# A change to a kernel

A Trainium2 kernel in Tile. Each change is traced through the code before it is run; then its result is given, and at the end why.

## The inputs

From the reference program:

~~~python
D_MODEL = 1024
BATCH = 1
SEQ = 256
DEPTH = 2
HEAD_DIM = 64
HEADS_PER_GROUP = D_MODEL // (2 * HEAD_DIM)
ATTN_GROUPS = ((128, 1), (512, 4), (2048, 16))
N_GROUPS = len(ATTN_GROUPS)
N_ATTN_HEADS = N_GROUPS * HEADS_PER_GROUP
GROUP_WIDTH = HEADS_PER_GROUP * HEAD_DIM
ATTN_OUT = GROUP_WIDTH
BLOCK = 128
REL_BUCKETS = 32
REL_MAX_DIST = 2048
NEG = -1e30
SSM_WIDTH = D_MODEL // 2
SSM_GROUP = 16
SSM_GROUPS = SSM_WIDTH // SSM_GROUP
SSM_STATE = 64
DT_MIN = 1e-3
DT_MAX = 1e-1
D_FF = 2816
QKV_COLS = 3 * N_GROUPS * GROUP_WIDTH
IN_COLS = QKV_COLS + SSM_WIDTH + 2 * D_MODEL
N_MOD = 9
EPS = 1e-6
kernel_name = "hybrid_dilated_attn_s5_macaron_adaln"
_drawn_inputs = setup_inputs
def setup_inputs(seed: int = 0) -> dict:
    key = jax.random.key(seed)
    ks = jax.random.split(key, 26)
    f32 = jnp.float32
    def nrm(k, shape, scale):
        return jax.random.normal(k, shape, f32) * scale
    G, P = SSM_GROUPS, SSM_STATE
    return {
        'x': nrm(ks[0], (BATCH, SEQ, D_MODEL), 1.0),
        'c': nrm(ks[1], (BATCH, D_MODEL), 1.0),
        'w_ada': nrm(ks[2], (DEPTH, D_MODEL, N_MOD * D_MODEL), 0.5 * D_MODEL ** -0.5),
        'b_ada': nrm(ks[3], (DEPTH, N_MOD * D_MODEL), 0.02),
        'norm_ffn1': 1.0 + nrm(ks[4], (DEPTH, D_MODEL), 0.05),
        'w_ffn1_in': nrm(ks[5], (DEPTH, D_MODEL, 2 * D_FF), D_MODEL ** -0.5),
        'w_ffn1_out': nrm(ks[6], (DEPTH, D_FF, D_MODEL), D_FF ** -0.5),
        'norm_mix': 1.0 + nrm(ks[7], (DEPTH, D_MODEL), 0.05),
        'w_in': nrm(ks[8], (DEPTH, D_MODEL, IN_COLS), D_MODEL ** -0.5),
        'rel_bias': nrm(ks[9], (REL_BUCKETS, N_ATTN_HEADS), 0.5),
        'lam_re': -0.5 + nrm(ks[10], (DEPTH, G, P), 0.01),
        'lam_im': jnp.tile(math.pi * jnp.arange(P, dtype=f32), (DEPTH, G, 1)),
        'log_dt': jax.random.uniform(ks[11], (DEPTH, G), f32, math.log(DT_MIN), math.log(DT_MAX)),
        'b_re': nrm(ks[12], (DEPTH, G, P, SSM_GROUP), (2 * SSM_GROUP) ** -0.5),
        'b_im': nrm(ks[13], (DEPTH, G, P, SSM_GROUP), (2 * SSM_GROUP) ** -0.5),
        'c_re': nrm(ks[14], (DEPTH, G, SSM_GROUP, P), SSM_STATE ** -0.5),
        'c_im': nrm(ks[15], (DEPTH, G, SSM_GROUP, P), SSM_STATE ** -0.5),
        'd_skip': nrm(ks[16], (DEPTH, G, SSM_GROUP), 1.0),
        'w_glu': nrm(ks[17], (DEPTH, SSM_WIDTH, 2 * D_MODEL), SSM_WIDTH ** -0.5),
        'w_attn_proj': nrm(ks[18], (DEPTH, ATTN_OUT, D_MODEL), ATTN_OUT ** -0.5),
        'w_out': nrm(ks[19], (DEPTH, D_MODEL, D_MODEL), D_MODEL ** -0.5),
        'norm_ffn2': 1.0 + nrm(ks[20], (DEPTH, D_MODEL), 0.05),
        'w_ffn2_in': nrm(ks[21], (DEPTH, D_MODEL, 2 * D_FF), D_MODEL ** -0.5),
        'w_ffn2_out': nrm(ks[22], (DEPTH, D_FF, D_MODEL), D_FF ** -0.5),
        'final_norm': 1.0 + nrm(ks[23], (D_MODEL,), 0.05),
    }
def setup_inputs(seed=0):
    import zlib
    import numpy as np
    out = dict(_drawn_inputs(seed))
    spreads = {}
    factors = {'b_ada': 2.945,
     'norm_ffn1': 5.343,
     'norm_mix': 7.953,
     'rel_bias': 2.725,
     'lam_re': 64.0,
     'lam_im': 56.288,
     'log_dt': 64.0,
     'b_re': 64.0,
     'b_im': 64.0,
     'c_re': 64.0,
     'c_im': 64.0,
     'norm_ffn2': 5.115}
    for name, (base, spread) in spreads.items():
        noise = np.random.default_rng([zlib.crc32(name.encode()), seed]).standard_normal(out[name].shape)
        drawn = base * np.exp(spread * noise) if base else spread * noise
        out[name] = __import__('jax').numpy.asarray(drawn.astype(out[name].dtype))
    for name, factor in factors.items():
        out[name] = (out[name] * factor).astype(out[name].dtype)
    return out
~~~

## The kernel

This version passes the check below. Parts that the changes do not touch are left out, as marked.

~~~python
import math
from contextlib import ExitStack
import numpy as np
import concourse.bass as bass
import concourse.tile as tile
from concourse import mybir
from concourse._compat import with_exitstack
F32 = mybir.dt.float32
F32R = mybir.dt.float32r
I32 = mybir.dt.int32
AF = mybir.ActivationFunctionType
ALU = mybir.AluOpType
E = mybir.EngineType
PSUM = bass.MemoryType.PSUM
DRAM = bass.MemoryType.DRAM
D = 1024
S = 256
L = 2
DFF = 2816
NH = 8
NG = 3
KC = D // 128
FC = DFF // 128
EPS = 1e-6
NEG = -1e30
GROUPS = ((128, 1), (512, 4), (2048, 16))
BLOCKS = ((0, -1), (0, 0), (1, 0), (2, 0), (0, 1))
NB = len(BLOCKS)
RAW = 4
NHB = 7
M0 = 6
X0 = 12, 19, 31, 37
def spread(nw, na):
    o = []
    for i in range(nw):
        o.append("w")
        o += ["a"] * ((i + 1) * na // nw - i * na // nw)
    return o
ADA_IN = (12, None, 12, 12, None, 4)
ADA_OUT = (2, None, 1, 6, None, 0)
ADA_MIX = (None, 10, None, None, 5, None)
BOOT = 8
GPS = 0
MIX0, MIXN = 16, 18
EARLY = 4
SOON = 100
J0 = 2, 0
J2 = 3, 1
NZ = 6
NATIVE = ()
UNITS = 33, 38, 33
def plan_units():
    kinds = []
    for sub in range(3 * L):
        if sub % 3 == 1:
            kinds += ["w"] * MIX0 + spread(MIXN, ADA_MIX[sub]) + ["w"] * (38 - MIX0 - MIXN)
        else:
            n = BOOT // 2 if sub == 0 else 6
            if sub == 0:
                kinds += ["w"] * n + ["a"] * 8
                n = EARLY
                kinds += ["w"] * n
                n += BOOT // 2
            else:
                kinds += ["w"] * n
            kinds += spread(22 - n, ADA_IN[sub]) + spread(8, ADA_OUT[sub]) + ["w"] * 3
    n = {"w": 0, "a": 0}
    order = []
    for k in kinds:
        order.append((k, n[k]))
        n[k] += 1
    return order, n["w"], n["a"]
def ada_chunks(gi):
    o = [(0, 0), (0, 1)] if gi == 0 else [((gi - 1) // 3, 3 * ((gi - 1) % 3) + 2)]
    if 0 < gi < 3 * L:
        o += [(gi // 3, 3 * (gi % 3)), (gi // 3, 3 * (gi % 3) + 1)]
    return o
def permutation():
    i = np.arange(S)
    return 2 * (i % 128) + i // 128
@with_exitstack
def trunk(ctx, tc, xT, cv, par, ssmp, cst, emat, tbl, wada, wpk, bmat, cmat, out):
    nc = tc.nc
    V, A, G, T, SY = nc.vector, nc.scalar, nc.gpsimd, nc.tensor, nc.sync
    order, NW, NA = plan_units()
    base = ctx.enter_context(tc.tile_pool(name="base", bufs=1))
    ring = ctx.enter_context(tc.tile_pool(name="ring", bufs=1))
    pp = ctx.enter_context(tc.tile_pool(name="pp", bufs=8, space=PSUM))
    dr = ctx.enter_context(tc.tile_pool(name="dr", bufs=1, space=DRAM))
    tmp = ctx.enter_context(tc.tile_pool(name="tmp", bufs=2))
    def bank(name):
        return pp.tile([128, 512], F32, tag="ps", name=name)
    pos = {u: i for i, u in enumerate(order)}
    first = [0]
    for sub in range(3 * L):
# ... lines 96 to 101 left out
    def pump(lim=len(order)):
        while state["dma"] < lim and state["dma"] < state["low"] + RAW:
            kind, i = order[state["dma"]]
            t = ring.tile([128, 2048], F32, tag="raw", bufs=RAW, name="raw")
            SY.dma_start(out=t, in_=(wpk if kind == "w" else wada)[i])
            raw[(kind, i)] = t
            state["dma"] += 1
    def finish(u):
        state["done"].add(pos[u])
        while state["low"] in state["done"]:
            state["low"] += 1
        pump()
    def take_ada():
        while state["ada"] >= 8 and state["low"] < len(order) and order[state["low"]][0] == "a":
            ada_unit()
    def split_one(low=None):
        if state["split"] == len(parts):
            return
        if low is None:
            low = V
            if state["gps"]:
                low = G
                state["gps"] -= 1
        i = parts[state["split"]]
        u = ("w", i // 2)
        assert u in raw, (u, state["dma"], state["low"], order[state["low"]])
        src = raw[u][:, (i % 2) * 1024:(i % 2) * 1024 + 1024]
        if 3 <= i < BOOT:
            hi, lo = (boot.tile([128, 8, 128], F32R, name=f"w{n}{i}") for n in ("hi", "lo"))
        else:
            hi = ring.tile([128, 8, 128], F32R, tag="hi", bufs=NHB, name="whi")
            lo = ring.tile([128, 8, 128], F32R, tag="lo", bufs=NHB, name="wlo")
        A.copy(out=hi.rearrange("p a b -> p (a b)"), in_=src)
        low.tensor_sub(out=lo.rearrange("p a b -> p (a b)"), in0=src, in1=hi.rearrange("p a b -> p (a b)"))
        halves[state["split"]] = (hi, lo)
        state["split"] += 1
        if i % 2:
            finish(u)
            del raw[u]
            take_ada()
    def look():
        lim = min(state["half"] + NHB, len(parts))
        while state["split"] < lim and ("w", parts[state["split"]] // 2) in raw:
            split_one()
    def half(ahead=True):
        i = state["half"]
        if ahead:
            look()
        assert i in halves, (i, state["split"], state["dma"], state["low"], order[state["low"]])
        state["half"] += 1
        return halves.pop(i)
    def several(n):
        i = state["half"]
        state["half"] += n
        return [halves.pop(i + j) for j in range(n)]
    cur = [None, 0]
    def wtile():
        if cur[0] is None or cur[1] == 8:
            cur[0], cur[1] = half(), 0
        k = cur[1]
        cur[1] += 1
        return cur[0][0][:, k, :], cur[0][1][:, k, :]
    def mm3(ps, wh, wl, hh, hl, start, stop):
        T.matmul(ps, lhsT=wh, rhs=hl, start=start, stop=False)
        T.matmul(ps, lhsT=wh, rhs=hh, start=False, stop=False)
        T.matmul(ps, lhsT=wl, rhs=hh, start=False, stop=stop)
    cs = base.tile([128, 385], F32, name="cs")
    prm = base.tile([128, 208], F32, name="prm")
    cb = base.tile([128, D], F32, name="cb")
    xt = base.tile([128, KC, S], F32, name="xt")
    xs = [xt[:, k, :] for k in range(KC)]
    prep_ctx = ExitStack()
    prep = prep_ctx.enter_context(tc.tile_pool(name="prep", bufs=1))
    ssp = prep.tile([128, 96], F32, name="ssp")
    A.dma_start(out=cb[0:1], in_=cv)
    SY.dma_start(out=xt, in_=xT)
    pump(1)
    SY.dma_start(out=cs[:, 0:129], in_=cst[:, 0:129])
    pump()
    SY.dma_start(out=prm, in_=par)
    SY.dma_start(out=ssp, in_=ssmp)
    ident = cs[:, 0:128]
    ones = cs[:, 128:129]
    tvec = cs[:, 129:385]
    norms = [prm[:, 8 * i:8 * i + 8] for i in range(7)]
    bada = [prm[:, 56 + 72 * l:56 + 72 * l + 72] for l in range(L)]
    dskip = prm[:, 200:208]
    one = prep.tile([1, 128], F32, name="one")
    V.memset(one, 1.0)
    cpi = base.tile([128, 2], F32, name="cpi")
    for i, v in enumerate((-0.25, math.pi / 2)):
        V.memset(cpi[:, i:i + 1], v)
    mod = {}
    agrp = {"gi": 0, "c": 0, "m": None}
    def ada_unit():
        u = ("a", state["ada"])
# ... lines 198 to 200 left out
        if agrp["c"] == 0:
            agrp["m"] = base.tile([128, 24], F32, name="mods", tag="mods", bufs=3)
        m = agrp["m"]
        for j in range(2):
            c = agrp["c"] if gi else 8 * j + agrp["c"] // 2
            wj = w[:, D * j:D * j + D]
            V.tensor_tensor_reduce(out=wj, in0=wj, in1=cb, scale=1.0, scalar=0.0, op0=ALU.mult, op1=ALU.add,
                                   accum_out=m[:, c:c + 1])
            agrp["c"] += 1
        finish(u)
# ... lines 211 to 220 left out
    def scale_of(sc, norm):
        s = base.tile([128, 8], F32, name="nscale", tag="nscale", bufs=2)
        V.scalar_tensor_tensor(out=s, in0=sc, scalar=1.0, in1=norm, op0=ALU.add, op1=ALU.mult)
        return s
    MU, AD, SU = ALU.mult, ALU.add, ALU.subtract
    def ts(o, i, s1, op0, s2=None, op1=None):
        if op1 is None:
            V.tensor_scalar(out=o, in0=i, scalar1=s1, scalar2=None, op0=op0)
        else:
            V.tensor_scalar(out=o, in0=i, scalar1=s1, scalar2=s2, op0=op0, op1=op1)
    def tt(o, a, b, op):
        V.tensor_tensor(out=o, in0=a, in1=b, op=op)
    def stt(o, a, s, b, op0, op1):
        V.scalar_tensor_tensor(out=o, in0=a, scalar=s, in1=b, op0=op0, op1=op1)
    stat = {}
    def stat_sq(k):
        t = tmp.tile([128, S], F32, name="sq", tag="sqa" if k == 0 else "sh", bufs=1 if k == 0 else 3)
        A.activation(out=t, in_=xs[k], func=AF.Square)
        stat[k] = t
        if k == 0:
            stat["acc"] = t
    def stat_add(k):
        if k > 0:
            V.tensor_tensor(out=stat["acc"], in0=stat["acc"], in1=stat.pop(k), op=ALU.add)
    def soon(fn):
        def run(*args):
            with tc.high_priority(offset=SOON):
                return fn(*args)
        return run
    @soon
    def stat_mm(*more):
        accs = [stat["acc"], *more]
        stat["ps"] = bank("stat")
        for t in range(2):
            for n, acc in enumerate(accs):
                T.matmul(stat["ps"][:, t:t + 1], lhsT=acc[:, 128 * t:128 * t + 128], rhs=ones, start=n == 0,
                         stop=n == len(accs) - 1)
    @soon
    def rstd_start():
        ms, mh = (tmp.tile([128, 2], F32, name=n, tag=n, bufs=1) for n in ("ms", "mh"))
        i0 = tmp.tile([128, 2], I32, name="ri", tag="ri", bufs=1)
        ts(ms, stat["ps"][:, 0:2], 1.0 / D, MU, EPS, AD)
        ts(i0, ms.bitcast(I32), -0.5, MU, 1597463007.0, AD)
        ts(mh, ms, -0.5, MU)
        ys = [i0.bitcast(F32)[:, c:c + 1] for c in range(2)]
        for n in range(3):
            tn = [tmp.tile([128, 1], F32, name="rt", tag="rt", bufs=4) for c in range(2)]
            yn = [tmp.tile([128, 1], F32, name="rn", tag="rn", bufs=4) for c in range(2)]
            for c in range(2):
                stt(tn[c], ys[c], mh[:, c:c + 1], ys[c], MU, MU)
            for c in range(2):
                stt(yn[c], tn[c], 1.5, ys[c], AD, MU)
            ys = yn
        return ys
    @soon
    def rstd_spread(ys):
        ps = bank("rstd")
        for t in range(2):
            T.matmul(ps[:, 128 * t:128 * t + 128], lhsT=ys[t].to_broadcast([128, 128]), rhs=ident,
                     start=True, stop=True)
        return ps[:, :S]
    def split_act(src, hi, lo):
        A.copy(out=hi, in_=src)
        V.tensor_sub(out=lo, in0=src, in1=hi)
    def h_tiles(r, scale, shift, hh, hl):
        def first(k):
            t = tmp.tile([128, S], F32, name="hn", tag="sh", bufs=3)
            if k % 2:
                stt(t, xs[k], scale[:, k:k + 1], r, MU, MU)
            else:
                tt(t, xs[k], r, MU)
            return t
        t = first(0)
        for k in range(KC):
            hh.append(base.tile([128, S], F32R, name=f"hh{k}", tag=f"hh{k}"))
            hl.append(base.tile([128, S], F32R, name=f"hl{k}", tag=f"hl{k}"))
            b = shift[:, k:k + 1]
            if k % 2:
                A.activation(out=hh[k], in_=t, func=AF.Identity, bias=b)
            else:
                A.activation(out=t, in_=t, func=AF.Identity, scale=scale[:, k:k + 1], bias=b)
                A.copy(out=hh[k], in_=t)
            n = first(k + 1) if k + 1 < KC else None
            if k % 2:
                stt(hl[k], t, b, hh[k], AD, SU)
            else:
                tt(hl[k], t, hh[k], SU)
            t = n
            yield
    @soon
    def add_to_x(k, ps, gate):
        V.scalar_tensor_tensor(out=xs[k], in0=ps, scalar=gate[:, k:k + 1], in1=xs[k], op0=ALU.mult, op1=ALU.add)
    NLT = L * 16
    def small(name, n=NLT, dt=F32):
        return base.tile([128, n], dt, name=name)
    MAGIC = 12582912.0
    LN2H = float(np.float32(0.693359375))
    LN2L = math.log(2.0) - 0.693359375
    def gts(o, i, s1, op0, s2=None, op1=None):
        if op1 is None:
            G.tensor_scalar(out=o, in0=i, scalar1=s1, scalar2=None, op0=op0)
        else:
            G.tensor_scalar(out=o, in0=i, scalar1=s1, scalar2=s2, op0=op0, op1=op1)
    def gtt(o, a, b, op):
        G.tensor_tensor(out=o, in0=a, in1=b, op=op)
    def gstt(o, a, s, b, op0, op1):
        t = base.tile([128, NLT], F32, name="gst", tag="gst", bufs=2)
        gts(t, a, s, op0)
        gtt(o, t, b, op1)
    def emit_exp(o, x, pool):
        n = NLT
        k = pool.tile([128, n], F32, name="e0", tag="e0")
        r = pool.tile([128, n], F32, name="e1", tag="e1")
        p = pool.tile([128, n], F32, name="e2", tag="e2")
        ki = pool.tile([128, n], I32, name="e3", tag="e3")
        k2 = pool.tile([128, n], F32, name="e4", tag="e4")
# ... lines 337 to 355 left out
        G.tensor_copy(out=o, in_=p)
    fhi, flo, fsum, mag, fre, fim = (small(n) for n in ("fhi", "flo", "fsum", "mag", "fre", "fim"))
    def ssm_params(pool):
        lre, lim, ldt = ssp[:, 0:32], ssp[:, 32:64], ssp[:, 64:96]
        def tl(nm):
            return pool.tile([128, NLT], F32, name=nm, tag=nm)
# ... lines 362 to 373 left out
        def trunc(v, bits):
            m, e = math.frexp(v)
            return math.ldexp(math.floor(m * 2 ** bits) / 2 ** bits, e)
# ... lines 377 to 420 left out
    wd = dr.tile([NH, NB, 256], F32, name="wd")
    tabd = [[dr.tile([128, 2, S], F32, name=f"tab{l}_{s}") for s in range(16)] for l in range(L)]
    def table_side(l, pool):
        def turns(s):
            c = 16 * l + s
            p = pool.tile([128, S], F32, name="tp", tag="tp", bufs=3)
            q = pool.tile([128, S], F32, name="tq", tag="tq", bufs=2)
            b = pool.tile([128, S], F32, name="tr", tag="tr", bufs=1)
            A.activation(out=p, in_=tvec, func=AF.Copy, scale=fhi[:, c:c + 1])
            A.activation(out=q, in_=tvec, func=AF.Copy, scale=flo[:, c:c + 1])
            gts(b, p, -0.125, AD, MAGIC, AD)
            gts(b, b, MAGIC, SU)
            gtt(p, p, b, SU)
            gtt(p, p, q, AD)
            return p
        ns = {}
        for s in range(18):
            if s < 16:
                ns[s] = turns(s)
                yield
            if s >= 2:
                n = ns.pop(s - 2)
                tab = pool.tile([128, 2, S], F32, name="tb", tag="tb", bufs=2)
                A.activation(out=tab[:, 0], in_=n, func=AF.Abs)
                A.activation(out=tab[:, 1], in_=n, func=AF.Abs, bias=cpi[:, 0:1])
                A.activation(out=tab, in_=tab, func=AF.Sin, scale=-2.0 * math.pi, bias=cpi[:, 1:2])
                G.dma_start(out=tabd[l][s - 2], in_=tab)
                yield
    def gate_of(sub):
        g = base.tile([128, 8], F32, name="gate", tag="gate", bufs=2)
        ts(g, mod[sub + 1][:, 0:8], 0.5, MU)
        return g
    def pre_of(sub):
        m = mod[sub]
        return scale_of(m[:, 16:24], norms[sub]), m[:, 8:16]
    def make_next(sub, pool):
# ... lines 457 to 459 left out
        if sub in NATIVE:
            z = pool.tile([128, KC, S + 2], F32, name="z")
            A.copy(out=z[:, :, S:S + 2], in_=shift.unsqueeze(2).to_broadcast([128, KC, 2]))
            return scale, shift, z
        z = pool.tile([128, KC, 2, S + 2], F32R, name="z")
        sh2 = shift.unsqueeze(2).to_broadcast([128, KC, 2])
        A.copy(out=z[:, :, 0, S:S + 2], in_=sh2)
        tt(z[:, :, 1, S:S + 2], sh2, z[:, :, 0, S:S + 2], SU)
        return scale, shift, z
    def z_act(k, nx):
        def scaled():
            if nx:
                o = nx[2][:, k, 0, :S] if len(nx[2].shape) == 4 else nx[2][:, k, :S]
                A.activation(out=o, in_=xs[k], func=AF.Copy, scale=nx[0][:, k:k + 1])
        if k < KC - 1:
            scaled()
        stat_sq(k)
        if k == KC - 1:
            scaled()
    def z_dve(k, nx):
        stat_add(k)
        if nx and len(nx[2].shape) == 4:
            stt(nx[2][:, k, 1, :S], xs[k], nx[0][:, k:k + 1], nx[2][:, k, 0, :S], MU, SU)
    @soon
    def after_x(k, nx):
        if k > 0:
            z_act(k - 1, nx)
        if k > 1:
            z_dve(k - 2, nx)
        if k == KC - 1:
            z_act(k, nx)
            z_dve(k - 1, nx)
            if nx:
                z_dve(k, nx)
            else:
                stat_mm(stat[k])
        if not nx:
            for j in [k - 1] * (k > 0) + [k] * (k == KC - 1):
                A.activation(out=xs[j], in_=xs[j], func=AF.Copy, scale=norms[6][:, j:j + 1])
    side = []
    def tick():
        while side:
            if side[0] is None:
                side.pop(0)
                break
            try:
                next(side[0])
                break
            except StopIteration:
                side.pop(0)
    def first_block(nx, sj, rj):
        scale, shift, z = nx
        look()
        hs = several(4)
        pss = [bank("b1") for _ in range(4)]
        def mm(j, w, k):
            mm3(pss[j][:, :S + 2], w[0][:, k, :], w[1][:, k, :], z[:, k, 0, :], z[:, k, 1, :], k == 0, k == KC - 1)
        hh, hl = [], []
        def steps(n, splits=0):
            for _ in range(n):
                next(ht, None)
            for _ in range(splits):
                split_one()
        for j in range(4):
            for k in range(5):
                mm(j, hs[j], k)
            if j == sj:
                stat_mm()
                ys = rstd_start()
        for j in range(4):
            for k in range(5, KC):
                mm(j, hs[j], k)
            if j == rj:
                rps = rstd_spread(ys)
                rs = tmp.tile([128, S], F32, name="rs", tag="sqa", bufs=1)
                A.copy(out=rs, in_=rps)
                ht = h_tiles(rs, scale, shift, hh, hl)
                steps(3, 1)
# ... lines 538 to 540 left out
        for j in range(4, NZ):
            pss.append(bank("b1"))
            w = several(1)[0]
            for k in range(KC):
                mm(j, w, k)
            if j == 4:
                state["gps"] = GPS
            split_one()
        return pss, rs, hh, hl
    def first_sublayer():
        params = ssm_params(prep)
        cps = [bank("c") for n in range(2)]
        for n in range(2):
            T.matmul(cps[n], lhsT=one[0:1], rhs=cb[0:1, 512 * n:512 * n + 512], start=True, stop=True)
        xr = boot.tile([128, KC, S], F32, name="xr")
        for k in range(KC):
            A.activation(out=xr[:, k, :], in_=xs[k], func=AF.Square)
            if k % 2:
                tt(xr[:, k, :], xr[:, k - 1, :], xr[:, k, :], AD)
            if k == 3 or k == 7:
                tt(xr[:, k, :], xr[:, k - 2, :], xr[:, k, :], AD)
        stat["acc"] = boot.tile([128, S], F32, name="sq")
        tt(stat["acc"], xr[:, 3, :], xr[:, 7, :], AD)
        stat_mm()
        split_one()
        split_one()
        eb = boot.tile([33, NB, 256], F32, name="eb")
        tb = boot.tile([33, 24], F32, name="tb")
        SY.dma_start(out=eb, in_=emat)
        SY.dma_start(out=tb, in_=tbl)
        ys = rstd_start()
        for n in range(2):
            A.activation(out=cb[:, 512 * n:512 * n + 512], in_=cps[n], func=AF.Silu)
        split_one()
        split_one()
        ps = rstd_spread(ys)
        r = boot.tile([128, S], F32, name="r0")
        A.copy(out=r, in_=ps)
        for k in range(4):
            gtt(xr[:, k, :], xs[k], r, MU)
        for k in range(4, KC):
            tt(xr[:, k, :], xs[k], r, MU)
            if k % 2:
                split_one()
        for i in range(6, BOOT):
            split_one()
        v = boot.tile([NH, NB, 256], F32, name="vsb")
        vps = [bank("vps") for _ in range(0, NB, 2)]
        for b, (g, d) in enumerate(BLOCKS):
            T.matmul(vps[b // 2][:NH, b % 2 * 256:b % 2 * 256 + 256], lhsT=tb[:, NH * g:NH * g + NH], rhs=eb[:, b, :],
                     start=True, stop=True)
        b1, sc, sh = (boot.tile([128, 8], F32, name=n) for n in ("b1", "sc", "sh"))
        stt(b1, bada[0][:, 8:16], 1.0, norms[0], AD, MU)
        hs = several(BOOT)
        pss = [bank("b1") for _ in range(BOOT)]
        hh, hl, late = [], [], []
        def low():
            if late:
                hl.append(base.tile([128, S], F32R, name=f"hl{len(hl)}", tag=f"hl{len(hl)}"))
                tt(hl[-1], late.pop(0), hh[len(hl) - 1], SU)
        def mms(k):
            for j in range(BOOT):
                T.matmul(pss[j][:, :S], lhsT=hs[j][0][:, k, :], rhs=hh[k], start=k == 0, stop=False)
                T.matmul(pss[j][:, :S], lhsT=hs[j][1][:, k, :], rhs=hh[k], start=False, stop=False)
            for j in range(BOOT):
                T.matmul(pss[j][:, :S], lhsT=hs[j][0][:, k, :], rhs=hl[k], start=False, stop=k == KC - 1)
        for k in range(KC):
            m = ada_unit()
            low()
            if k:
                mms(k - 1)
            A.activation(out=sc[:, k:k + 1], in_=m[:, 8 + k:9 + k], func=AF.Identity, scale=norms[0][:, k:k + 1],
                         bias=b1[:, k:k + 1])
            A.activation(out=sh[:, k:k + 1], in_=m[:, k:k + 1], func=AF.Identity, bias=bada[0][:, k:k + 1])
            t = boot.tile([128, S], F32, name="hb", tag="hb", bufs=2)
            a = base.tile([128, S], F32R, name=f"hh{k}", tag=f"hh{k}")
            A.activation(out=t, in_=xr[:, k, :], func=AF.Identity, scale=sc[:, k:k + 1], bias=sh[:, k:k + 1])
            A.copy(out=a, in_=t)
            hh.append(a)
            late.append(t)
            if k == 0:
                for b in range(0, NB, 2):
                    n = min(NB - b, 2)
                    A.copy(out=v[:, b:b + n, :], in_=vps[b // 2][:NH, :256 * n].rearrange("p (b c) -> p b c", c=256))
        low()
        for n in params:
            pass
        G.dma_start(out=wd, in_=v)
        SY.dma_start(out=cs[:, 129:385], in_=cst[:, 129:385])
        mms(KC - 1)
        split_one()
        split_one()
        return pss, hh, hl
    def backwards(t):
        e = t[:, 127:128]
        return bass.AP(tensor=e.tensor, offset=e.offset, ap=[list(e.ap[0]), [128, 2], [-1, 128]])
    def in_time(t):
        return t.rearrange("p (m k) -> p k m", k=2)
    def first_out(ps, rs):
        t = tmp.tile([128, S], F32, name="fo", tag="sh", bufs=3)
        b = tmp.tile([128, 1], F32, name="fb", tag="fb", bufs=4)
        tt(t, ps[:, :S], rs, MU)
        V.tensor_copy(out=b, in_=ps[:, S:S + 1])
        return t, b
    boot_ctx = ExitStack()
    boot = boot_ctx.enter_context(tc.tile_pool(name="boot", bufs=1))
    def ffn_sub(sub, nx, close):
        if nx is None:
            with tc.manual_schedule():
                pss, hh, hl = first_sublayer()
            rs = None
        else:
            with tc.manual_schedule(engines={E.PE}):
                pss, rs, hh, hl = first_block(nx, *(J2 if sub % 3 == 2 else J0))
        close()
        fctx = ExitStack()
        fp = fctx.enter_context(tc.tile_pool(name=f"ffn{sub}", bufs=1, reuse_waits="tile"))
        if sub in (0, 2):
            side.extend([None] * (21 if sub == 0 else 8) + [table_side(sub // 2, fp)])
        ah, al = [], []
        def flat(t):
            return t.rearrange("p a b -> p (a b)")
        def column(q, j, ahead):
            if pss:
                return pss.pop(0), rs is not None
            ps = bank("pc") if q is None else q
            wh, wl = half(ahead)
            for k in range(KC):
                mm3(ps[:, j * S:j * S + S], wh[:, k, :], wl[:, k, :], hh[k], hl[k], k == 0, k == KC - 1)
            return ps[:, j * S:j * S + S], False
        for p in range(FC // 2):
            sl = fp.tile([128, 2, S], F32, name="sl", tag="sl", bufs=2)
            mu = fp.tile([128, 2, S], F32, name="mu", tag="mu", bufs=2)
            a = fp.tile([128, 2, S], F32R, name=f"ah{p}")
            b = fp.tile([128, 2, S], F32R, name=f"al{p}")
            for g in range(2):
                q = None if len(pss) > 1 else bank("pc")
                whole = not pss
                for j in range(2):
                    ps, rough = column(q, j, p < FC // 2 - 1 or g == 0)
                    if rough:
                        t, c = first_out(ps, rs)
                        if g == 0:
                            A.activation(out=sl[:, j], in_=t, func=AF.Silu, bias=c)
                        else:
                            stt(mu[:, j], t, c, sl[:, j], AD, MU)
                    elif not whole:
                        if g == 0:
                            A.activation(out=sl[:, j], in_=ps[:, :S], func=AF.Silu)
                        else:
                            V.tensor_mul(out=mu[:, j], in0=sl[:, j], in1=ps[:, :S])
                if whole:
                    if g == 0:
                        A.activation(out=flat(sl), in_=q, func=AF.Silu)
                    else:
                        V.tensor_mul(out=flat(mu), in0=flat(sl), in1=q)
                tick()
            tick()
            split_act(flat(mu), flat(a), flat(b))
            ah += [a[:, 0], a[:, 1]]
            al += [b[:, 0], b[:, 1]]
        gate = gate_of(sub)
        nxt = make_next(sub + 1, fp)
        for d in range(KC):
            ps = bank("fo")
            for k in range(FC):
                wh, wl = wtile()
                mm3(ps[:, :S], wh, wl, ah[k], al[k], k == 0, k == FC - 1)
                if k % 6 == 5:
                    tick()
            add_to_x(d, ps[:, :S], gate)
            after_x(d, nxt)
        while side:
            tick()
        return nxt, fctx.close
    def mix_sub(sub, l, nx, close):
        with tc.manual_schedule(engines={E.PE}):
            pss, rs, hh, hl = first_block(nx, *(J2 if sub % 3 == 2 else J0))
        close()
        mctx = ExitStack()
        mp = mctx.enter_context(tc.tile_pool(name=f"mix{sub}", bufs=1, reuse_waits="tile"))
        if 1:
            sctx = ExitStack()
            sp = sctx.enter_context(tc.tile_pool(name=f"ssm{sub}", bufs=1, reuse_waits="tile"))
            bT = sp.tile([128, 1024], F32, name="bT", tag="pq", bufs=1)
            bh, bl = (sp.tile([128, 2, 4, 128], F32R, name=n) for n in ("bh", "bl"))
            G.dma_start(out=bT, in_=bmat[l].rearrange("p a b c -> p (a b c)"))
            split_act(bT, bh.rearrange("p a b c -> p (a b c)"), bl.rearrange("p a b c -> p (a b c)"))
            tabs, bts = {}, {}
            def load_tab(s):
                tabs[s] = sp.tile([128, 2, S], F32, name="tab", tag="tab", bufs=3)
                G.dma_start(out=tabs[s], in_=tabd[l][s])
            def load_bias(p):
                bts[p] = mp.tile([128, 2, 128 * NB], F32, name="bt", tag="bt", bufs=1)
                row = wd[2 * p, 0:1, :]
                G.dma_start(out=bts[p].rearrange("p a (b c) -> p (a b) c", c=128),
                            in_=bass.AP(tensor=row.tensor, offset=row.offset, ap=[[1, 128], [256, 2 * NB], [1, 128]]))
            for s in range(3):
                load_tab(s)
            load_bias(0)
            cT = sp.tile([128, 2, 16, 16], F32, name="cT", tag="xs", bufs=2)
            ct = sp.tile([128, 2, 16, 16], F32, name="ct", tag="xs", bufs=2)
            cw = sp.tile([128, 2, 16, 32], F32, name="cw")
            G.dma_start(out=cT, in_=cmat[l])
            G.memset(cw, 0.0)
            frb = fre[:, 16 * l:16 * l + 16].unsqueeze(2).to_broadcast([128, 16, 16])
            fib = fim[:, 16 * l:16 * l + 16].unsqueeze(2).to_broadcast([128, 16, 16])
            def ctt(o, a, b, op):
                V.tensor_tensor(out=o, in0=a, in1=b, op=op)
            ctt(ct[:, 0], cT[:, 0], frb, MU)
            ctt(ct[:, 1], cT[:, 1], fib, MU)
            for g in range(2):
                r = slice(64 * g, 64 * g + 64)
                ctt(cw[r, 0, :, 16 * g:16 * g + 16], ct[r, 0], ct[r, 1], SU)
            G.tensor_scalar(out=cT[:, 0], in0=cT[:, 0], scalar1=-1.0, scalar2=None, op0=MU)
            ctt(ct[:, 0], cT[:, 0], fib, MU)
            ctt(ct[:, 1], cT[:, 1], frb, MU)
# ... lines 758 to 761 left out
            for j in range(4):
                t, c = first_out(pss.pop(0), rs)
                a = sp.tile([128, S], F32R, name="uh", tag="uh", bufs=4)
                b = sp.tile([128, S], F32R, name="ul", tag="ul", bufs=4)
                t = t.rearrange("p (k m) -> p k m", k=2)
                A.activation(out=in_time(a), in_=t, func=AF.Identity, bias=c)
                stt(in_time(b), t, c, in_time(a), AD, SU)
                uh.append(a)
# ... lines 770 to 772 left out
            def at(slot, fn, *args):
                ev.setdefault(slot, []).append((fn, args))
            def tock():
                for fn, args in ev.pop(now[0], ()):
                    fn(*args)
                now[0] += 1
            prods, yps, bus, yys = {}, {}, {}, {}
            def ssm_in(s):
                q, jj = divmod(s, 4)
                ps = bank("bu")
                r = slice(32 * jj, 32 * jj + 32)
                for i in range(2):
                    for n, (w, u) in enumerate(((bh, ul), (bh, uh), (bl, uh))):
                        T.matmul(ps[:, i * S:i * S + S], lhsT=w[r, i, q, :], rhs=u[q][r], start=n == 0, stop=n == 2,
                                 tile_position=(32 * jj, 0))
                bus[s] = ps
            def ssm_turn(s):
                tab = tabs[s]
                pv = bus.pop(s).rearrange("p (i t) -> p i t", i=2)
                pq = sp.tile([128, 2, 2, S], F32, name="pq", tag="pq", bufs=1)
                p1, p2 = pq[:, 0], pq[:, 1]
                tt(pq, pv.unsqueeze(1).to_broadcast([128, 2, 2, S]),
                   tab.unsqueeze(2).to_broadcast([128, 2, 2, S]), MU)
                tt(p1[:, 0], p1[:, 0], p2[:, 1], AD)
                tt(p1[:, 1], p1[:, 1], p2[:, 0], SU)
                prods[s] = (p1, p2)
            def ssm_scan(s):
# ... lines 800 to 805 left out
                x = sp.tile([128, 2, S], F32, name="xs", tag="xs", bufs=2)
# ... lines 807 to 811 left out
            def ssm_out(s):
                q, jj = divmod(s, 4)
                if jj == 1:
                    yps[q] = bank("yps")
                for i in range(2):
                    for j2 in (jj - 1, jj):
                        T.matmul(yps[q][32 * j2:32 * j2 + 32, :S], lhsT=cw[:, i, 4 * q + j2, :],
                                 rhs=prods[4 * q + j2][:, i], start=i == 0, stop=i == 1,
                                 tile_position=(0, 32 * j2))
            def ssm_skip(q):
                yys[q] = tmp.tile([128, S], F32, name="yy", tag="sqa", bufs=1)
                d = dskip[:, 4 * l + q:4 * l + q + 1]
                stt(yys[q], uh[q], d, yps.pop(q)[:, :S], MU, AD)
                stt(yys[q], ul[q], d, yys[q], MU, AD)
            def ssm_gelu(q):
                g = yys[q]
                A.activation(out=g, in_=g, func=AF.Gelu_apprx_tanh)
                yh.append(sp.tile([128, S], F32R, name="yh", tag="uh", bufs=4))
                A.copy(out=yh[q].rearrange("p (k m) -> p k m", k=2), in_=in_time(g))
            def ssm_low(q):
                yl.append(sp.tile([128, S], F32R, name="yl", tag="ul", bufs=4))
                V.tensor_tensor(out=yl[q].rearrange("p (k m) -> p k m", k=2), in0=in_time(yys.pop(q)),
                                in1=yh[q].rearrange("p (k m) -> p k m", k=2), op=SU)
            oh = mp.tile([128, 4, S], F32R, name="oh")
            ol = mp.tile([128, 4, S], F32R, name="ol")
            qk, vv, po, pr, pts, dgs = {}, {}, {}, {}, {}, []
            KTS = (((0, 1), (0, 0), (1, 0), (2, 0)), ((0, 1), (1, 1), (2, 1), (0, 0)))
            def att_s(p, qt):
                t = qk[p]
                pr[p, qt] = [bank("lg") for j in range(2)]
                for n, (g, kt) in enumerate(KTS[qt]):
                    for j in range(2):
                        T.matmul(pr[p, qt][j][:, 128 * n:128 * n + 128],
                                 lhsT=t[64 * j:64 * j + 64, g, 128 * qt:128 * qt + 128],
                                 rhs=t[64 * j:64 * j + 64, 3 + g, 128 * kt:128 * kt + 128],
                                 start=True, stop=True, tile_position=(64 * j, 0))
            def att_max(p, qt, j):
                bt = bts[p]
                lg = mp.tile([128, 512], F32, name="lg", tag="lg", bufs=4)
                st = mp.tile([128, 4], F32, name="st", tag="st", bufs=4)
                V.tensor_tensor_reduce(out=lg, in0=pr[p, qt][j], in1=bt[:, j, 128 * qt:128 * qt + 512], scale=1.0,
                                       scalar=-3.0e38, op0=AD, op1=ALU.max, accum_out=st[:, 0:1])
                ts(st[:, 1:2], st[:, 0:1], -1.0, MU)
                pr[p, qt][j] = (lg, st)
                if qt == 1 and p < 3 and j == 1:
                    load_bias(p + 1)
            def att_exp(p, qt):
                for lg, st in pr[p, qt]:
                    A.activation(out=lg, in_=lg, func=AF.Exp, bias=st[:, 1:2], accum_out=st[:, 2:3])
            def att_norm(p, qt):
                for lg, st in pr[p, qt]:
                    V.reciprocal(out=st[:, 3:4], in_=st[:, 2:3])
                    A.activation(out=lg, in_=lg, func=AF.Copy, scale=st[:, 3:4])
            def att_t(p, qt):
                pts[p, qt] = []
                for lg, st in pr.pop((p, qt)):
                    pt = bank("pt")
                    for n in range(4):
                        T.transpose(pt[:, 128 * n:128 * n + 128], lg[:, 128 * n:128 * n + 128], ident)
                    pts[p, qt].append(pt)
            def att_ev(p, qt):
                o = []
                for pt in pts[p, qt]:
                    ptb = mp.tile([128, 512], F32, name="ptb", tag="ptb", bufs=2)
                    A.copy(out=ptb, in_=pt)
                    o.append(ptb)
                pts[p, qt] = o
            def att_v(p, qt):
                vt = vv[p // 2]
                if qt == 0:
                    po[p] = bank("po")
                pb = pts.pop((p, qt))
                for n, (g, kt) in enumerate(KTS[qt]):
                    for j in range(2):
                        h = 2 * p + j
                        T.matmul(po[p][64 * j:64 * j + 64, 128 * qt:128 * qt + 128],
                                 lhsT=vt[:, g, kt, 64 * (h % 4):64 * (h % 4) + 64],
                                 rhs=pb[j][:, 128 * n:128 * n + 128], start=n == 0, stop=n == 3,
                                 tile_position=(0, 64 * j))
            def att_out(p):
                split_act(backwards(po.pop(p)), oh[:, p, :].rearrange("p (k m) -> p k m", k=2),
                          ol[:, p, :].rearrange("p (k m) -> p k m", k=2))
# ... lines 894 to 915 left out
            def v_quad(b):
                t = mp.tile([128, 3, 2, 256], F32, name="vt", tag="vt", bufs=2)
# ... lines 918 to 933 left out
            def qk_pair(p):
                t = mp.tile([128, 6, S], F32, name="qk", tag="qk", bufs=2)
# ... lines 936 to 960 left out
            for i in range(3):
                big = mp.tile([128, 3, 512], F32, name="thb", tag="qk" if i else "vt", bufs=2)
# ... lines 963 to 983 left out
            for dp in range(4):
# ... lines 985 to 991 left out
                tb = mp.tile([128, 512], F32, name="tb", tag="lg", bufs=4)
# ... lines 993 to 996 left out
                for j in range(2):
                    k = 2 * dp + j
                    a = base.tile([128, S], F32R, name=f"hh{k}", tag=f"hh{k}")
                    b = base.tile([128, S], F32R, name=f"hl{k}", tag=f"hl{k}")
# ... lines 1001 to 1006 left out
            nxt = make_next(sub + 1, mctx.enter_context(tc.tile_pool(name=f"z{sub}", bufs=1, reuse_waits="tile")))
# ... lines 1008 to 1013 left out
            for d in range(KC):
                if d < 4:
                    ps = pss[d]
                else:
                    ps = bank("mo")
                    wh, wl = half()
                    for k in range(KC):
# ... lines 1021 to 1023 left out
        return nxt, mctx.close
    nx, close = None, boot_ctx.close
    for l in range(L):
        nx, close = ffn_sub(3 * l, nx, close)
        if l == 0:
            done = close
            def close():
                done()
                prep_ctx.close()
        nx, close = mix_sub(3 * l + 1, l, nx, close)
        nx, close = ffn_sub(3 * l + 2, nx, close)
    r = rstd_spread(rstd_start())
    for k in range(0, KC, 2):
        tt(xt[:, k:k + 2, :], xt[:, k:k + 2, :], r.unsqueeze(1).to_broadcast([128, 2, S]), MU)
        SY.dma_start(out=out[:, k:k + 2, :], in_=xt[:, k:k + 2, :])
    close()
def tiles(w):
    k, n = w.shape
    return w.reshape(k // 128, 128, n // 128, 128).transpose(0, 2, 1, 3)
def pack_layer(l, a):
    seq = []
    def cols(t, n):
        seq.append(t[:, n])
    def ffn(w_in, w_out):
        t = tiles(w_in)
        for p in range(FC // 2):
            for half in range(2):
                for j in range(2):
                    cols(t, half * FC + 2 * p + j)
        t = tiles(w_out)
        for d in range(KC):
            cols(t, d)
# ... lines 1056 to 1059 left out
    def vq(b):
        for g in range(NG):
            n = 24 + 4 * g + 2 * b
            seq.append(t[:, n:n + 2].reshape(16, 128, 128))
    def qkp(p):
        for i in range(2):
            for g in range(NG):
                cols(t, 12 * i + 4 * g + p)
# ... lines 1068 to 1090 left out
def t5_bucket(dist):
    max_exact = 16
    d = np.maximum(dist, max_exact).astype(np.float32)
    large = max_exact + (np.log(d / max_exact) / np.log(2048 / max_exact) * (32 - max_exact)).astype(np.int32)
    large = np.minimum(large, 31)
    return np.where(dist < max_exact, dist, large).astype(np.int32)
def layouts(a):
    f = np.float32
    perm = permutation()
    xT = a["x"][0][perm].T.reshape(KC, 128, S).transpose(1, 0, 2)
    par = np.zeros((128, 208), f)
    nm = [a["norm_ffn1"], a["norm_mix"], a["norm_ffn2"]]
    for s in range(6):
        par[:, 8 * s:8 * s + 8] = nm[s % 3][s // 3].reshape(8, 128).T
    par[:, 48:56] = a["final_norm"].reshape(8, 128).T
    for l in range(L):
        par[:, 56 + 72 * l:56 + 72 * l + 72] = a["b_ada"][l].reshape(72, 128).T
    for l in range(L):
        par[:, 200 + 4 * l:204 + 4 * l] = a["d_skip"][l].reshape(4, 128).T
    ssmp = np.zeros((128, 96), f)
    for l in range(L):
        for i, v in enumerate((a["lam_re"][l], a["lam_im"][l], np.repeat(a["log_dt"][l][:, None], 64, axis=1))):
            ssmp[:, 32 * i + 16 * l:32 * i + 16 * l + 16] = v.reshape(16, 128).T
    cst = np.ones((128, 385), f)
    cst[:, 0:128] = np.eye(128)
    cst[:, 129:385] = np.arange(S)
    emat = np.zeros((33, NB, 256), f)
    for b, (g, odd) in enumerate(BLOCKS):
        w, d = GROUPS[g]
        for n in range(256):
            delta = 254 - 2 * n + odd
            if delta >= 0 and delta % d == 0 and delta <= w:
                emat[int(t5_bucket(np.array(delta))), b, n] = 1.0
            else:
                emat[32, b, n] = NEG
    tbl = np.concatenate([a["rel_bias"], np.ones((1, 24), f)], axis=0)
    t = a["w_ada"][0][:, :2 * D].T.reshape(2, 8, 128, 1024).transpose(1, 2, 0, 3)
    wada = [t[:, :, ::1].reshape(8, 128, 2048)]
    for gi in range(1, 3 * L + 1):
        for l, j in ada_chunks(gi):
            w = a["w_ada"][l][:, 1024 * j:1024 * j + 1024].T.reshape(4, 2, 128, 1024).transpose(0, 2, 1, 3)
            wada.append(w.reshape(4, 128, 2048))
    wada = np.concatenate(wada, axis=0)
    wp = np.concatenate([pack_layer(l, a) for l in range(L)], axis=0)
    wpk = wp.reshape(-1, 16, 128, 128).transpose(0, 2, 1, 3).reshape(-1, 128, 2048)
    bmat = np.zeros((L, 128, 2, 4, 128), f)
    cmat = np.zeros((L, 128, 2, 16, 16), f)
    for l in range(L):
        for i, (b, c) in enumerate(((a["b_re"], a["c_re"]), (a["b_im"], a["c_im"]))):
            for g in range(32):
                q, r = divmod(g, 8)
                gl = g % 2
                bmat[l, 16 * r:16 * r + 16, i, q, 64 * gl:64 * gl + 64] = b[l, g].T
                cmat[l, 64 * gl:64 * gl + 64, i, g // 2] = c[l, g].T
    return dict(xT=xT, cv=a["c"], par=par, ssmp=ssmp, cst=cst, emat=emat, tbl=tbl, wada=wada, wpk=wpk, bmat=bmat, cmat=cmat)
def kernel(**inputs):
    import concourse.bacc as bacc
    from concourse.bass_utils import run_bass_kernel_spmd
    a = {k: np.asarray(v) for k, v in inputs.items()}
    lay = layouts(a)
    nc = bacc.Bacc("TRN2", target_bir_lowering=False, num_devices=1)
    arrays, args = {}, []
    for name, v in lay.items():
        v = np.ascontiguousarray(v)
        arrays[name] = v
        args.append(nc.dram_tensor(name, v.shape, mybir.dt.from_np(v.dtype), kind="ExternalInput").ap())
    args.append(nc.dram_tensor("out", (128, KC, S), F32, kind="ExternalOutput").ap())
    with tile.TileContext(nc, schedule_with_timeline_sim=True) as tc:
        with tc.manual_schedule(engines={E.SP, E.Pool, E.Activation}):
            trunk(tc, *args)
    r = run_bass_kernel_spmd(nc, [arrays], core_ids=[0])
    o = r.results[0]["out"]
    y = o.transpose(1, 0, 2).reshape(D, S).T
    res = np.empty((1, S, D), np.float32)
    res[0, permutation()] = y
    return res
~~~

## The check

Each version is built for the chip and then run in the instruction-level simulator with its race detector on. The run must end, and the outputs must be finite and agree with the reference within bounds. A version can fail by a data race, a semaphore race, a deadlock, NaN or inf, wrong values, a read of memory that it has not written, or a refusal by the build. The simulator fills memory that was never written with NaN and refuses most reads of bytes that still belong to an earlier tile. Tile gives a tile its slot at its first write; tiles of one tag take their slots in the order in which the code first writes them, while other ready work may be reordered; a deadlock over slots is found when the kernel is built. The race detector takes semaphore waits and drains, with what follows from them, as order. Queue order serves between TensorE's matmuls and transposes, except in the row-tile case below; on another engine it does not order a compute instruction's write after an earlier compute instruction's read, whatever the distance. It also counts as data races, when nothing orders them, two engines on one PSUM bank and 32-partition quadrant, reads included; two matmuls from different row tiles of one tiling mode into one bank and quadrant; and two Pool instructions in which different Q7 cores both read or both write the same 16 partitions, the cores being counted from each operand's start partition. A wait on an engine's compute instruction covers its earlier compute instructions. Most reads of SBUF or PSUM bytes last written under another tensor's name are refused, padding included.

## Change 1, to the kernel above

~~~diff
--- before.py
+++ after.py
@@ -79,7 +79,7 @@
     i = np.arange(S)
     return 2 * (i % 128) + i // 128
 @with_exitstack
-def trunk(ctx, tc, xT, cv, par, ssmp, cst, emat, tbl, wada, wpk, bmat, cmat, out):
+def trunk(ctx, tc, xT, xtok, cv, par, ssmp, cst, emat, tbl, wada, wpk, bmat, cmat, out):
     nc = tc.nc
     V, A, G, T, SY = nc.vector, nc.scalar, nc.gpsimd, nc.tensor, nc.sync
     order, NW, NA = plan_units()
@@ -172,14 +172,22 @@
     xs = [xt[:, k, :] for k in range(KC)]
     prep_ctx = ExitStack()
     prep = prep_ctx.enter_context(tc.tile_pool(name="prep", bufs=1))
+    boot_ctx = ExitStack()
+    boot = boot_ctx.enter_context(tc.tile_pool(name="boot", bufs=1))
     ssp = prep.tile([128, 96], F32, name="ssp")
     A.dma_start(out=cb[0:1], in_=cv)
-    SY.dma_start(out=xt, in_=xT)
+    xk = boot.tile([128, 2, D], F32, name="xk")
+    for t in range(2):
+        SY.dma_start(out=xk[:, t], in_=xtok[:, t])
+    eb = boot.tile([33, NB, 256], F32, name="eb")
+    tb = boot.tile([33, 24], F32, name="tb")
+    SY.dma_start(out=cs[:, 0:129], in_=cst[:, 0:129])
+    SY.dma_start(out=eb, in_=emat)
+    SY.dma_start(out=tb, in_=tbl)
     pump(1)
-    SY.dma_start(out=cs[:, 0:129], in_=cst[:, 0:129])
-    pump()
     SY.dma_start(out=prm, in_=par)
     SY.dma_start(out=ssp, in_=ssmp)
+    pump()
     ident = cs[:, 0:128]
     ones = cs[:, 128:129]
     tvec = cs[:, 129:385]
@@ -256,10 +264,10 @@
                 T.matmul(stat["ps"][:, t:t + 1], lhsT=acc[:, 128 * t:128 * t + 128], rhs=ones, start=n == 0,
                          stop=n == len(accs) - 1)
     @soon
-    def rstd_start():
+    def rstd_start(sums=None):
         ms, mh = (tmp.tile([128, 2], F32, name=n, tag=n, bufs=1) for n in ("ms", "mh"))
         i0 = tmp.tile([128, 2], I32, name="ri", tag="ri", bufs=1)
-        ts(ms, stat["ps"][:, 0:2], 1.0 / D, MU, EPS, AD)
+        ts(ms, stat["ps"][:, 0:2] if sums is None else sums, 1.0 / D, MU, EPS, AD)
         ts(i0, ms.bitcast(I32), -0.5, MU, 1597463007.0, AD)
         ts(mh, ms, -0.5, MU)
         ys = [i0.bitcast(F32)[:, c:c + 1] for c in range(2)]
@@ -549,46 +557,37 @@
         return pss, rs, hh, hl
     def first_sublayer():
         params = ssm_params(prep)
+        next(params)
         cps = [bank("c") for n in range(2)]
         for n in range(2):
             T.matmul(cps[n], lhsT=one[0:1], rhs=cb[0:1, 512 * n:512 * n + 512], start=True, stop=True)
-        xr = boot.tile([128, KC, S], F32, name="xr")
-        for k in range(KC):
-            A.activation(out=xr[:, k, :], in_=xs[k], func=AF.Square)
-            if k % 2:
-                tt(xr[:, k, :], xr[:, k - 1, :], xr[:, k, :], AD)
-            if k == 3 or k == 7:
-                tt(xr[:, k, :], xr[:, k - 2, :], xr[:, k, :], AD)
-        stat["acc"] = boot.tile([128, S], F32, name="sq")
-        tt(stat["acc"], xr[:, 3, :], xr[:, 7, :], AD)
-        stat_mm()
-        split_one()
-        split_one()
-        eb = boot.tile([33, NB, 256], F32, name="eb")
-        tb = boot.tile([33, 24], F32, name="tb")
-        SY.dma_start(out=eb, in_=emat)
-        SY.dma_start(out=tb, in_=tbl)
-        ys = rstd_start()
         for n in range(2):
             A.activation(out=cb[:, 512 * n:512 * n + 512], in_=cps[n], func=AF.Silu)
-        split_one()
-        split_one()
-        ps = rstd_spread(ys)
-        r = boot.tile([128, S], F32, name="r0")
-        A.copy(out=r, in_=ps)
-        for k in range(4):
-            gtt(xr[:, k, :], xs[k], r, MU)
-        for k in range(4, KC):
-            tt(xr[:, k, :], xs[k], r, MU)
-            if k % 2:
-                split_one()
-        for i in range(6, BOOT):
-            split_one()
-        v = boot.tile([NH, NB, 256], F32, name="vsb")
         vps = [bank("vps") for _ in range(0, NB, 2)]
         for b, (g, d) in enumerate(BLOCKS):
             T.matmul(vps[b // 2][:NH, b % 2 * 256:b % 2 * 256 + 256], lhsT=tb[:, NH * g:NH * g + NH], rhs=eb[:, b, :],
                      start=True, stop=True)
+        sums = boot.tile([128, 2], F32, name="sums")
+        for t in range(2):
+            A.activation(out=xt[:, 4 * t:4 * t + 4, :].rearrange("p a b -> p (a b)"), in_=xk[:, t], func=AF.Square,
+                         accum_out=sums[:, t:t + 1])
+        ys = rstd_start(sums)
+        dg = boot.tile([128, 2, 128], F32, name="dg")
+        for t in range(2):
+            ts(dg[:, t], ident, ys[t], MU)
+        xr = boot.tile([128, KC, S], F32, name="xr")
+        split_one()
+        split_one()
+        for k in range(0, KC, 2):
+            ps = bank("xr")
+            for j in range(2):
+                for t in range(2):
+                    T.matmul(ps[:, S * j + 128 * t:S * j + 128 * t + 128], lhsT=xk[:, t, 128 * (k + j):128 * (k + j) + 128],
+                             rhs=dg[:, t], start=True, stop=True)
+            A.copy(out=xr[:, k:k + 2, :].rearrange("p a b -> p (a b)"), in_=ps)
+        for i in range(2, BOOT):
+            split_one(G if i == 5 else None)
+        v = boot.tile([NH, NB, 256], F32, name="vsb")
         b1, sc, sh = (boot.tile([128, 8], F32, name=n) for n in ("b1", "sc", "sh"))
         stt(b1, bada[0][:, 8:16], 1.0, norms[0], AD, MU)
         hs = several(BOOT)
@@ -625,8 +624,8 @@
         low()
         for n in params:
             pass
-        G.dma_start(out=wd, in_=v)
         SY.dma_start(out=cs[:, 129:385], in_=cst[:, 129:385])
+        SY.dma_start(out=xt, in_=xT)
         mms(KC - 1)
         split_one()
         split_one()
@@ -642,8 +641,6 @@
         tt(t, ps[:, :S], rs, MU)
         V.tensor_copy(out=b, in_=ps[:, S:S + 1])
         return t, b
-    boot_ctx = ExitStack()
-    boot = boot_ctx.enter_context(tc.tile_pool(name="boot", bufs=1))
     def ffn_sub(sub, nx, close):
         if nx is None:
             with tc.manual_schedule():
@@ -656,7 +653,7 @@
         fctx = ExitStack()
         fp = fctx.enter_context(tc.tile_pool(name=f"ffn{sub}", bufs=1, reuse_waits="tile"))
         if sub in (0, 2):
-            side.extend([None] * (21 if sub == 0 else 8) + [table_side(sub // 2, fp)])
+            side.extend([None] * (12 if sub == 0 else 8) + [table_side(sub // 2, fp)])
         ah, al = [], []
         def flat(t):
             return t.rearrange("p a b -> p (a b)")
@@ -706,7 +703,7 @@
             for k in range(FC):
                 wh, wl = wtile()
                 mm3(ps[:, :S], wh, wl, ah[k], al[k], k == 0, k == FC - 1)
-                if k % 6 == 5:
+                if k % 8 == 7:
                     tick()
             add_to_x(d, ps[:, :S], gate)
             after_x(d, nxt)
@@ -1098,6 +1095,7 @@
     f = np.float32
     perm = permutation()
     xT = a["x"][0][perm].T.reshape(KC, 128, S).transpose(1, 0, 2)
+    xtok = a["x"][0][perm].reshape(2, 128, D).transpose(1, 0, 2)
     par = np.zeros((128, 208), f)
     nm = [a["norm_ffn1"], a["norm_mix"], a["norm_ffn2"]]
     for s in range(6):
@@ -1142,7 +1140,7 @@
                 gl = g % 2
                 bmat[l, 16 * r:16 * r + 16, i, q, 64 * gl:64 * gl + 64] = b[l, g].T
                 cmat[l, 64 * gl:64 * gl + 64, i, g // 2] = c[l, g].T
-    return dict(xT=xT, cv=a["c"], par=par, ssmp=ssmp, cst=cst, emat=emat, tbl=tbl, wada=wada, wpk=wpk, bmat=bmat, cmat=cmat)
+    return dict(xT=xT, xtok=xtok, cv=a["c"], par=par, ssmp=ssmp, cst=cst, emat=emat, tbl=tbl, wada=wada, wpk=wpk, bmat=bmat, cmat=cmat)
 def kernel(**inputs):
     import concourse.bacc as bacc
     from concourse.bass_utils import run_bass_kernel_spmd
~~~

### Trace

1. The diff, hunk by hunk.
   - `trunk` gains the DRAM input `xtok`.
   - `boot` opens right after `prep`. `xk` [128,2,1024], `eb` and `tb` become early boot tiles. The SP queue order changes, and the `xT` load leaves the front.
   - `rstd_start(sums=None)` can take an SBUF source.
   - `first_sublayer`: `next(params)` moves early. Squares go into `xt` as scratch with `accum_out` into `sums` [128,2]. `dg` [128,2,128] is new. Four `xr` banks are written by matmul. The eight splits are regrouped, with `G` for i == 5.
   - After `for n in params`: `G.dma_start(out=wd, in_=v)` is deleted, and an `xT` load is added after the `cs` load.
   - The late `boot` creation is deleted. Side padding goes from 21 to 12, and the tick test becomes `k % 8 == 7`.
   - `layouts` adds `xtok` and returns it.

2. Argument binding. `layouts` returns `xT, xtok, cv, ...`, and `trunk` takes `xT, xtok, cv, ...` in the same order. `a["x"][0][perm].reshape(2,128,D).transpose(1,0,2)` puts permuted token 128t+p at partition p, slot t. Each DMA `xk[:, t] <- xtok[:, t]` is [128,1024] on both sides. The shapes agree.

3. Statistics. For t=0 the Square reads `xk[:,0]` (1024 elements) and writes `xt[:,0:4,:]`, which is 4*256 = 1024 elements. For t=1 it writes `xt[:,4:8,:]`. `sums[:,t]` is then the sum over features for 128 tokens, the same quantity as `stat["ps"][:,t]`. `1/D` and `EPS` are applied as before. `stat["ps"]` is not evaluated when `sums` is given, and `soon` forwards the argument. `stat["acc"]` is set again by `stat_sq(0)` before its next use.

4. Is the normalised transpose right? `ts(dg[:,t], ident, ys[t], MU)` makes diag(rstd). The matmul computes lhsT.T @ rhs, so out[f,n] = sum over tokens of xk[token,f]*diag, which is x[n,f]*rstd[n]. For k=0, j=0, t=0 the columns are 0:128. For k=6, j=1, t=1 they are 384:512 with features 896:1024. Each output range is written once with start and stop, nothing accumulates across ranges, and one bank holds 512 fp32. The copy to `xr[:,k:k+2,:]` also moves 512. The values match the old `xs[k]*r`.

5. PSUM slots. `c` takes 2, `vps` 3 and `xr` 4, so 9 tiles share 8 slots. The ninth reuses the first `c` bank, whose reader `A.activation(...Silu)` now stands before the `xr` copies on ScalarE. Then `pss` wants 8. Its first matmuls come in `mms(0)` at k=1, after the k=0 `A.copy(out=v...)` releases `vps`, and after the four `xr` copies. No cycle appears.

6. Splits and the raw ring. `pump(1)` and then `pump()` bring RAW = 4 units, w0 to w3, which are halves 0 to 7. Two splits plus `range(2, 8)` make 8, as before (2+2+2+2), so `hs = several(BOOT)` finds all of them. At i == 5, `G.tensor_sub` reads `raw` and `hi` and writes `lo`, all in SBUF. That is legal for GpSimd, which is barred from PSUM, and Tile adds the cross-engine waits.

7. `xt` lifetime. Squares write it, then `SY.dma_start(out=xt, in_=xT)` overwrites it under the same tile name, a WAW that Tile orders. The first printed reader afterwards is `add_to_x(0, ...)`, which waits on that DMA. The old readers `xs[k]` in `first_sublayer` are gone. On SP the load follows raw loads whose slots are freed by `ada_unit` calls that do not need `xt` in the printed lines. Part of `ada_unit` is left out, so nothing is claimed for those lines.

8. Pools and space. The order prep, boot is unchanged, and `close` still ends boot before `ffn0` opens. Boot adds `xk` 8 KiB and `dg` 1 KiB, and drops `sq` and `r0`, 2 KiB. Net growth is about 7 KiB against the 208 KiB that the Trainium skill's SBUF page gives as usable. The large parts are ring 32+56 KiB, boot about 70 KiB and base a little over 31 KiB. That leaves a margin.

9. `next(params)` runs a first piece of `ssm_params` earlier. Its body is partly left out. `ssp` is loaded by an SP DMA traced before it. The remaining `for n in params` completes the rest.

10. Does anything replace the deleted `G.dma_start(out=wd, in_=v)`? `wd = dr.tile([NH, NB, 256], ...)` is a DRAM tile. In the added lines `wd` does not occur. The vps matmuls remain, and so does `A.copy(out=v[:, b:b + n, :], ...)`, so `v` is filled for b = 0, 2, 4, yet no printed line reads `v` any more. The neighbouring added line writes `xt`, not `wd`. The original transfer was the only printed write of `wd`.

11. Who reads it? In `mix_sub`, `load_bias(0)` takes `row = wd[2 * p, 0:1, :]` and issues `G.dma_start(out=bts[p]..., in_=bass.AP(tensor=row.tensor, ...))`. The pattern is [[1,128],[256,10],[1,128]], so p=0 covers elements 0 to 127+2304+127 = 2558 of `wd`, two heads' 2560 words less one. `load_bias(p+1)` repeats this for p = 1, 2, 3, and layer 1 does it all again. Every one of these bytes lacks a writer.

12. Consequence. The memory is either refused as unwritten or delivered as the NaN fill. If delivered, `att_max` would meet the NaN when it adds `bt` to the logits. The origin in both cases is the unwritten read of `wd` at the first `load_bias(0)`, ahead of any arithmetic on it.

13. Side work. First-phase ticks are 11*3 = 33, and the output phase now ticks at k = 7 and 15, 16 in all. `while side: tick()` drains the rest before `mix_sub`, so every `tabd` tile has its writer. This place is sound.

14. Weighing. The new transpose path, bank reuse and `xt` scratch hold up. The lost `wd` store is certain on every schedule and is met at the first bias load. The forecast is a read of never-written memory, with NaN as the second possibility should the DMA read itself be let through.

Verdict before the run: it reads memory that it has not written, or goes out of bounds (chance of passing: 3 in 100).

### Result

The version produced NaN or inf.

~~~text
NonfiniteError: wd_112 has 163840 nan elements, 100%
~~~

## Trying a fix

Steps 10 and 11 found this: `wd_112` is the DRAM tile `wd`, and 163840 is 128*10*128, the elements that the `load_bias` pattern reads, all NaN. The repair restores the deleted store from `v` in its old place, after `v` is filled.

~~~diff
--- before.py
+++ after.py
@@ -625,4 +625,5 @@
         for n in params:
             pass
+        G.dma_start(out=wd, in_=v)
         SY.dma_start(out=cs[:, 129:385], in_=cst[:, 129:385])
         SY.dma_start(out=xt, in_=xT)
~~~

The store covers all 8*5*256 words of `wd` from `v`, which the copies at k == 0 fill completely, and Tile orders the later bias loads after it. It adds no tile and no space. The risk left is a second fault hidden by the first, in the early `next(params)`, the PSUM reuse or the left-out lines; the printed lines show none, so passing is likely. Chance of passing: 91 in 100.

The patched version passed the check.

The pass confirms that the lost store was the fault, and that no second one stopped this check; the patched version was not run on a chip. The patch cures it: `wd` again gets its contents from `v` before `mix_sub` reads them. It gives up no part of what the change set out to do, and no other printed DRAM tile lost its store. The change's other hunks were run only together.

## Why change 1 failed

The deciding rule is plain dataflow in the code: a DRAM tile must be written before a DMA reads it. The NaN fill is the stated behaviour of the simulator. Before the change, the store in `first_sublayer` stood ahead of every `load_bias`. A chip would be harmed too: no printed instruction puts the bias and mask values into `wd`, so attention would add whatever the DRAM held. The chip outcome was not run.

The trace in hindsight. The cause was right; the form put first was not. Steps 10 and 11 decided it, by asking what replaces the deleted store and who reads `wd`. Step 14 put "a read of never-written memory" first, "with NaN as the second possibility"; the run reported NaN on `wd` itself. Step 12 had left both forms open. These recounts hold: last element 2558, 33 and 16 ticks, 9 tiles over 8 slots, about 7 KiB growth. Step 11's "two heads' 2560 words less one" does not: within each 256-word block the pattern reaches only words 0 to 254, so it names 10 * 255 = 2550 distinct words and leaves out ten. That does not touch the cause, since none of the words has a writer. Steps 7 and 9 rested partly on left-out lines of `ada_unit` and `ssm_params`, and step 6 on the unprinted definition of `parts`. The patched version adds only the store, so its pass settles the doubts about transpose, banks, space and `xt` scratch under this check.

To carry over. When a change moves or deletes lines, find for each DMA store among them the later reads of its DRAM tile and the line that now writes those bytes before them. Here the reader sits in another function and reaches `wd` through a hand-built access pattern.
